# A change to a kernel

A Trainium2 kernel in raw Bass. Each change is traced through the code before it is run; then its result is given, and at the end why.

## The reference

~~~python
import jax, jax.numpy as jnp
from jax import lax
import numpy as np
D_MODEL = 1024
BATCH = 1
SEQ = 256
DEPTH = 2
N_MEM = 256
POOL_WINDOWS = (2, 4, 8, 16)
N_POOL_GROUPS = 4
POOL_WIDTH = D_MODEL // 2
POOL_GROUP = POOL_WIDTH // N_POOL_GROUPS
CONV_WIDTH = D_MODEL // 2
CONV_K = 3
N_XHEADS = 4
XHEAD_DIM = D_MODEL // N_XHEADS
D_FF = 2816
N_EXPERTS = 8
TOP_K = 2
D_FF_EXPERT = 3584
EPS = 1e-6
N_DENSE = (DEPTH + 1) // 2
N_MOE = DEPTH // 2
IN_WIDTH = POOL_WIDTH + 3 * CONV_WIDTH + 2 * D_MODEL
kernel_name = "hybrid_pool_shortconv_xattn_moe"
def rmsnorm(x, g):
    xf = x.astype(jnp.float32)
    y = xf * lax.rsqrt(jnp.mean(xf * xf, axis=-1, keepdims=True) + EPS)
    return (y * g.astype(jnp.float32)).astype(x.dtype)
def pool_mixer(u, w_group, scale):
    s = u.shape[1]
    uf = u.astype(jnp.float32)
    pos1 = jnp.arange(1, s + 1, dtype=jnp.float32)[None, :, None]
    outs = []
    for g, w in enumerate(POOL_WINDOWS):
        ug = uf[..., g * POOL_GROUP:(g + 1) * POOL_GROUP]
        cs = jnp.cumsum(ug, axis=1)
        lag = jnp.pad(cs, ((0, 0), (w, 0), (0, 0)))[:, :s]
        mean = (cs - lag) / jnp.minimum(pos1, float(w))
        outs.append(mean - ug)
    p = jnp.stack(outs, axis=2).astype(u.dtype)
    y = jnp.einsum('bsgc,gcd->bsgd', p, w_group)
    return y.reshape(u.shape) * scale
def short_conv(z, conv_w):
    s = z.shape[1]
    zp = jnp.pad(z, ((0, 0), (CONV_K - 1, 0), (0, 0)))
    y = conv_w[0] * zp[:, 0:s]
    for k in range(1, CONV_K):
        y = y + conv_w[k] * zp[:, k:k + s]
    return y
def cross_attention(h, mem_n, wq, wk, wv, wo):
    b, s, _ = h.shape
    m = mem_n.shape[1]
    q = (h @ wq).reshape(b, s, N_XHEADS, XHEAD_DIM)
    k = (mem_n @ wk).reshape(b, m, N_XHEADS, XHEAD_DIM)
    v = (mem_n @ wv).reshape(b, m, N_XHEADS, XHEAD_DIM)
    sc = jnp.einsum('bshd,bmhd->bhsm', q, k).astype(jnp.float32) * (XHEAD_DIM ** -0.5)
    p = jax.nn.softmax(sc, axis=-1).astype(v.dtype)
    o = jnp.einsum('bhsm,bmhd->bshd', p, v).reshape(b, s, D_MODEL)
    return o @ wo
def swiglu(h, wg, wu, wd):
    return (jax.nn.silu(h @ wg) * (h @ wu)) @ wd
def moe_ffn(h, w_router, wg, wu, wd):
    b, s, d = h.shape
    hf = h.reshape(b * s, d)
    logits = (hf @ w_router).astype(jnp.float32)
    topv, topi = lax.top_k(logits, TOP_K)
    wts = jax.nn.softmax(topv, axis=-1)
    gate = jnp.sum(jax.nn.one_hot(topi, N_EXPERTS, dtype=jnp.float32) * wts[..., None], axis=1)
    out = jnp.zeros_like(hf)
    for e in range(N_EXPERTS):
        out = out + gate[:, e:e + 1].astype(hf.dtype) * swiglu(hf, wg[e], wu[e], wd[e])
    return out.reshape(b, s, d)
def setup_inputs(seed: int = 0) -> dict:
    key = jax.random.key(seed)
    ks = jax.random.split(key, 32)
    f32 = jnp.float32
    def nrm(k, shape, fan_in):
        return jax.random.normal(k, shape, f32) * (fan_in ** -0.5)
    def gain(k, shape):
        return 1.0 + 0.05 * jax.random.normal(k, shape, f32)
    return {
        "x": jax.random.normal(ks[0], (BATCH, SEQ, D_MODEL), f32),
        "mem": jax.random.normal(ks[1], (BATCH, N_MEM, D_MODEL), f32),
        "g_mix": gain(ks[2], (DEPTH, D_MODEL)),
        "w_in": nrm(ks[3], (DEPTH, D_MODEL, IN_WIDTH), D_MODEL),
        "w_pool_group": nrm(ks[4], (DEPTH, N_POOL_GROUPS, POOL_GROUP, POOL_GROUP), POOL_GROUP),
        "pool_scale": gain(ks[5], (DEPTH, POOL_WIDTH)),
        "w_pool_out": nrm(ks[6], (DEPTH, POOL_WIDTH, D_MODEL), POOL_WIDTH),
        "conv_w": nrm(ks[7], (DEPTH, CONV_K, CONV_WIDTH), CONV_K),
        "w_conv_out": nrm(ks[8], (DEPTH, CONV_WIDTH, D_MODEL), CONV_WIDTH),
        "w_mix_out": nrm(ks[9], (DEPTH, D_MODEL, D_MODEL), D_MODEL),
        "g_xattn": gain(ks[10], (DEPTH, D_MODEL)),
        "g_mem": gain(ks[11], (DEPTH, D_MODEL)),
        "w_xq": nrm(ks[12], (DEPTH, D_MODEL, D_MODEL), D_MODEL),
        "w_xk": nrm(ks[13], (DEPTH, D_MODEL, D_MODEL), D_MODEL),
        "w_xv": nrm(ks[14], (DEPTH, D_MODEL, D_MODEL), D_MODEL),
        "w_xo": nrm(ks[15], (DEPTH, D_MODEL, D_MODEL), D_MODEL),
        "g_ffn": gain(ks[16], (DEPTH, D_MODEL)),
        "w_ff_gate": nrm(ks[17], (N_DENSE, D_MODEL, D_FF), D_MODEL),
        "w_ff_up": nrm(ks[18], (N_DENSE, D_MODEL, D_FF), D_MODEL),
        "w_ff_down": nrm(ks[19], (N_DENSE, D_FF, D_MODEL), D_FF),
        "w_router": nrm(ks[20], (N_MOE, D_MODEL, N_EXPERTS), D_MODEL),
        "w_e_gate": nrm(ks[21], (N_MOE, N_EXPERTS, D_MODEL, D_FF_EXPERT), D_MODEL),
        "w_e_up": nrm(ks[22], (N_MOE, N_EXPERTS, D_MODEL, D_FF_EXPERT), D_MODEL),
        "w_e_down": nrm(ks[23], (N_MOE, N_EXPERTS, D_FF_EXPERT, D_MODEL), D_FF_EXPERT),
        "g_final": gain(ks[24], (D_MODEL,)),
    }
def reference(x, mem, g_mix, w_in, w_pool_group, pool_scale, w_pool_out, conv_w, w_conv_out, w_mix_out,
              g_xattn, g_mem, w_xq, w_xk, w_xv, w_xo, g_ffn, w_ff_gate, w_ff_up, w_ff_down,
              w_router, w_e_gate, w_e_up, w_e_down, g_final):
    o_c = POOL_WIDTH
    o_b = o_c + CONV_WIDTH
    o_u = o_b + CONV_WIDTH
    o_g = o_u + CONV_WIDTH
    for l in range(DEPTH):
        h = rmsnorm(x, g_mix[l])
        z = h @ w_in[l]
        u_pool = z[..., :o_c]
        c_gate = z[..., o_c:o_b]
        b_gate = z[..., o_b:o_u]
        u_conv = z[..., o_u:o_g]
        gates = jax.nn.sigmoid(z[..., o_g:].astype(jnp.float32)).astype(x.dtype)
        y_pool = pool_mixer(u_pool, w_pool_group[l], pool_scale[l]) @ w_pool_out[l]
        y_conv = (b_gate * short_conv(c_gate * u_conv, conv_w[l])) @ w_conv_out[l]
        merged = gates[..., :D_MODEL] * y_pool + gates[..., D_MODEL:] * y_conv
        x = x + merged @ w_mix_out[l]
        h = rmsnorm(x, g_xattn[l])
        mem_n = rmsnorm(mem, g_mem[l])
        x = x + cross_attention(h, mem_n, w_xq[l], w_xk[l], w_xv[l], w_xo[l])
        h = rmsnorm(x, g_ffn[l])
        if l % 2 == 0:
            i = l // 2
            x = x + swiglu(h, w_ff_gate[i], w_ff_up[i], w_ff_down[i])
        else:
            i = l // 2
            x = x + moe_ffn(h, w_router[i], w_e_gate[i], w_e_up[i], w_e_down[i])
    return rmsnorm(x, g_final)
_drawn_inputs = setup_inputs
def setup_inputs(seed=0):
    import zlib
    import numpy as np
    out = dict(_drawn_inputs(seed))
    spreads = {}
    factors = {'g_xattn': 3.273, 'g_mem': 2.887}
    for name, (base, spread) in spreads.items():
        noise = np.random.default_rng([zlib.crc32(name.encode()), seed]).standard_normal(out[name].shape)
        drawn = base * np.exp(spread * noise) if base else spread * noise
        out[name] = __import__('jax').numpy.asarray(drawn.astype(out[name].dtype))
    for name, factor in factors.items():
        out[name] = (out[name] * factor).astype(out[name].dtype)
    return out
~~~

## The kernel

This version passes the check below. Parts that the changes do not touch are left out, as marked.

~~~python
import concourse.bass as bass
from concourse import mybir
F32 = mybir.dt.float32
F32R = mybir.dt.float32r
I32 = mybir.dt.int32
ALU = mybir.AluOpType
ACT = mybir.ActivationFunctionType
AX_X = mybir.AxisListType.X
P = 128
EPS = 1e-6
UNIT = 2048
RAW = 6
SPL = 3
SG = 3
CAP = 32 * SG
LOW = 32 * (SG - 1)
BIG = 3.0e38
HP = P // 2
QP = P // 4
FIRST = 7
# ... lines 21 to 24 left out
ROUNDS = 2
def trunk(nc, a, out):
    SEQ, D = a["x"].shape[1:]
    DEPTH = a["w_in"].shape[0]
    NT, KD = SEQ // P, D // P
    HALF = D // 2
    NG = HALF // P
    DFF = a["w_ff_gate"].shape[2]
    NE, DFE = a["w_e_gate"].shape[1], a["w_e_gate"].shape[3]
    NH = 4
    HD = D // NH
    C = 512
    WIDE = (512, 384)
    OVER = ROUNDS * NE
    COLS = NE - 1 + OVER + 1
    WINDOWS = (2, 4, 8, 16)
    PAD = max(WINDOWS)
    CK = a["conv_w"].shape[1]
    FH = DFF // 2
# ... lines 44 to 49 stand in the diff
        for k in range(0, kts, per):
            units.append((w, k, min(per, kts - k), col, cols))
    def add_square(w, chunks=(0, 1)):
# ... lines 53 to 79 left out
    U0 = len(units)
# ... lines 81 to 87 left out
    place_of = {}
    def place(name, shape, dt, where=None):
        size = 4
        for s in shape[1:]:
            size *= s
        if where is None:
            where = at["top"]
            at["top"] += (size + 63) // 64 * 64
        place_of[name] = where
        return nc.alloc_sbuf_tensor_at(name, shape, dt, offset=where)
# ... lines 98 to 102 left out
    kT = place("kT", [P, KD, SEQ], F32)
# ... lines 104 to 118 left out
    ring, ring_end = moe_top + 8192, at["top"]
    ident = place("ident", [P, P], F32)
# ... lines 121 to 127 left out
    rstd = place("rstd", [P, NORMS, NT], F32)
    mhalf = place("minus_half", [P, NT], F32)
    mx = place("max_s", [P, DEPTH, NH, NT], F32)
# ... lines 131 to 137 stand in the diff
    xm = place("mem_norm", [P, NT, D], F32, sc + 24576)
    rows = place("const_rows", [P, P], F32, sc + 8192)
    cg = place("c_gateT", [P, NG, SEQ], F32, sc)
    bg = place("b_gateT", [P, NG, SEQ], F32, sc + 4096)
    up = place("u_pool_pad", [P, NG, PAD + SEQ], F32, sc + 8192)
# ... lines 143 to 152 left out
    hg = place("h_tok", [P, NT, D], F32, place_of["kT"])
    m0 = moe_top
    def moe(name, shape, dt, region):
        t = place(name, shape, dt, region[0])
        n = 4
        for s in shape[1:]:
            n *= s
        region[0] += (n + 63) // 64 * 64
        assert region[0] <= region[1], name
        return t
    work = [m0, m0 + 6144]
    fixed = [m0 + 6144, m0 + 8192]
    small = [place_of["w_group"], place_of["w_group"] + 2048]
# ... lines 166 to 172 stand in the diff
    ones = moe("ones", [P, P], F32, fixed)
    wr2 = moe("w_rout_parts", [P, KD, 2 * NE], F32R, fixed)
    rev = moe("rev_index", [P, NT, NE], F32, small)
    rt = [moe(f"route{i}", [P, NT, NE], F32, small) for i in range(6)]
    rc = [moe(f"route_c{i}", [P, NT], F32, small) for i in range(9)]
    lgt = moe("logits", [P, NT, NE], F32, small)
    pos = moe("rank", [P, NT, NE], F32, small)
    gate = moe("gate", [P, NT, NE], F32, small)
    posv = moe("rank_of_visit", [P, NT, COLS], F32, small)
    gatev = moe("gate_of_visit", [P, NT, COLS], F32, small)
    above, within = [moe(f"rank_{n}", [P, NT, NE], F32, small) for n in ("above", "within")]
# ... lines 184 to 186 left out
    e_iota = moe("expert_iota", [P, NE], F32, tables)
    rank_of = moe("rank_of_visit_no", [P, NE], F32, tables)
    by_load = moe("rank_by_load", [P, NE], F32, tables)
    eid = moe("expert_of_visit", [P, NE], I32, tables)
    nvis = moe("last_visit", [P, 1], I32, tables)
    gc = moe("gate_slot", [P, 1], F32, tables)
    first_silu = moe("first_silu", [P, 1], F32, tables)
# ... lines 194 to 204 stand in the diff
    TURN = len(order)
    order += [("gate", 1, k) for k in range(4, KD)] + [("up", 1, k) for k in range(KD)]
    order += [("down", 0, k) for k in range(2, 8)] + [("down", 1, k) for k in range(4)]
    BODY = len(order)
    def first_of(w, g):
        return order.index((w, g, 0))
# ... lines 211 to 222 left out
    def covered(i):
        other = range(TURN, BODY) if i < TURN else range(TURN)
        return max(n for n in other if span[n][0] < span[i][1])
    names = """const_loaded mem_loaded mem_t1_loaded x_loaded wpg_loaded wrt_loaded gbc_loaded setup_done
        consts_done consts_used hi_ready lo_ready unit_used sumsq_ready rstd_ready xn_ready tp_done hi_evac
# ... lines 228 to 235 stand in the diff
        ctx.enter_context(nc.sbuf_tensor("arena", [P, arena_size // 4], F32))
        ps = ctx.enter_context(nc.psum_tensor("ps", [P, 8, 512], F32))
        s = {n: ctx.enter_context(nc.semaphore(n)) for n in names}
        raw_loaded = [ctx.enter_context(nc.semaphore(f"raw_loaded{i}")) for i in range(RAW)]
        moe_loaded = [ctx.enter_context(nc.semaphore(f"moe_loaded{i}")) for i in range(BODY)]
# ... lines 241 to 247 left out
        def bank(b):
            return ps[:, b, :]
# ... lines 250 to 254 left out
            return t[:, 0:nk * nn].rearrange("p (k n) -> p k n", k=nk)
        def cols(ap, c):
# ... lines 257 to 264 stand in the diff
        def groups_of(v):
            return SG - 1 if isinstance(v, int) and v in LIGHT else SG
        def landed(v):
            return every(v, 16, 16)
# ... lines 269 to 274 left out
        with nc.Block() as block:
            @block.sync
            def _(sp):
                def load_unit(u):
                    w, k, nk, col, nn = units[u]
                    if u >= RAW:
                        sp.wait_ge(s["lo_ready"], u - RAW + 1)
# ... lines 282 to 285 left out
                sp.dma_start(xm[:, 0, :], mem_rows[:, 0, :]).then_inc(s["mem_loaded"], 16)
                sp.dma_start(xm[:, 1:, :], mem_rows[:, 1:, :]).then_inc(s["mem_t1_loaded"], 16)
# ... lines 288 to 296 left out
                sp.dma_start(x[:], a["x"][0].rearrange("(t p) d -> p t d", p=P)).then_inc(s["x_loaded"], 16)
                load_unit(2)
# ... lines 299 to 304 stand in the diff
                        sp.dma_start(xm[:], mem_rows).then_inc(s["mem_loaded"], 16)
                        sp.wait_ge(s["group_done"], 1)
                        sp.dma_start(wpg[:], a["w_pool_group"][1].rearrange("g c d -> c g d")).then_inc(s["wpg_loaded"], 16)
                    load_unit(u)
                sp.wait_ge(s["merged_ready"], 2 * DEPTH)
                sp.dma_start(gbc[:], a["g_ffn"][1:2, :].broadcast_to([P, D])).then_inc(s["gbc_loaded"], 16)
                def load_expert_unit(i, e):
                    w, g, k = order[i]
                    if w == "down":
                        r, n = WIDE[g] // P, words(i) // D
                        q, part = divmod(k, r // n)
                        r0 = 4 * WIDE[0] * g + q * WIDE[g]
                        src = a["w_e_down"][0][bass.ds(e, 1), r0:r0 + WIDE[g], :].rearrange("e (p r) n -> p (e r) n", r=r)
                        src = src[:, part * n:(part + 1) * n, :]
                        dst = unit_t[i][:].rearrange("p (r n) -> p r n", n=D)
                    else:
                        c0 = 4 * WIDE[0] * g
                        src = a["w_e_" + w][0][bass.ds(e, 1), k * P:(k + 1) * P, c0:c0 + 4 * WIDE[g]].rearrange("e p n -> p e n")
                        dst = unit_t[i][:].rearrange("p (r n) -> p r n", r=1)
                    sp.dma_start(dst, src).then_inc(moe_loaded[i], 16)
# ... lines 325 to 333 stand in the diff
                        sp.wait_ge(s["unit_used"], mix_start[-1])
                    elif 3 <= block < 7:
                        sp.wait_ge(s["lo_ready"], U0 - RAW + block - 3 + 1)
                    elif block == 7:
                        sp.wait_ge(s["scores_done"], NH * DEPTH)
                    elif block == 8:
                        sp.wait_ge(s["o_done"], NH * DEPTH)
                    elif 12 <= block < 14:
                        sp.wait_ge(s["lo_ready"], U0 - 2 + block - 12 + 1)
                    elif 14 <= block < 20:
                        sp.wait_ge(s["unit_used"], U0 - SPL + (block - 14) // 2 + 1)
                    elif block == 20:
                        sp.wait_ge(s["unit_used"], U0)
                left = 0
                for i in range(TURN):
# ... lines 349 to 351 left out
                    load_expert_unit(i, FIRST)
                for i in range(TURN, BODY):
                    ring_wait(i, 0)
# ... lines 355 to 369 stand in the diff
            def _(pool):
                chain = [0]
                def link(ins):
                    chain[0] += 1
                    ins.then_inc(s["pool_chain"], 1)
                    pool.wait_ge(s["pool_chain"], chain[0])
                link(pool.memset(ident[:], 0.0))
                link(pool.affine_select(out=ident[:], in_=ident[:], compare_op=ALU.not_equal, fill=1.0, base=0,
                                        pattern=[[-1, P]], channel_multiplier=1))
                link(pool.memset(mhalf[:], -0.5))
                link(pool.iota(inv[:, :, :], pattern=[[0, NG], [1, PAD]], base=1, channel_multiplier=0,
# ... lines 381 to 386 stand in the diff
                    pool.wait_ge(s["sumsq_ready"], parts)
                    link(pool.tensor_tensor(sst[:, n, 0, :], ss[:, n, 0, :], ss[:, n, 1, :], ALU.add))
                    link(pool.tensor_scalar(sst[:, n, 1, :], sst[:, n, 0, :], 1.0 / D, EPS, ALU.mult, ALU.add))
                    pool.tensor_tensor(rstd[:, n, :], sst[:, n, 1, :], mhalf[:], ALU.pow).then_inc(s["rstd_ready"], 1)
                def pads(u_first):
                    pool.wait_ge(s["unit_used"], u_first + 1)
# ... lines 393 to 404 left out
                link(pool.iota(rev[:, :, :], pattern=[[0, NT], [-1, NE]], base=NE, channel_multiplier=0,
                               allow_small_or_imprecise_dtypes=True))
# ... lines 407 to 412 stand in the diff
                          allow_small_or_imprecise_dtypes=True)
                for v, r in enumerate(RANK_OF_VISIT):
                    link(pool.memset(rank_of[:, v:v + 1], float(r)))
                root(7, 32)
                def over_e(r):
                    return r.unsqueeze(1).to_broadcast([P, NE, NE])
                less, at_visit, prod = table
                count, key, cap, eidf, over, any_over, none_over = row
# ... lines 421 to 429 left out
                def total(dst, m):
                    link(pool.tensor_tensor(m[:, :, 0:4], m[:, :, 0:4], m[:, :, 4:8], ALU.add))
                    link(pool.tensor_tensor(m[:, :, 0:2], m[:, :, 0:2], m[:, :, 2:4], ALU.add))
                    link(pool.tensor_tensor(dst, m[:, :, 0], m[:, :, 1], ALU.add))
# ... lines 434 to 462 left out
                pool.wait_ge(s["s_ready"], 1)
# ... lines 464 to 466 left out
                for t in range(NT):
                    per_visit(posv[:, t, 0:NE], within[:, t, :])
                fill_columns(posv, float(CAP), above[:]).then_inc(s["table_ready"], 1)
                pool.wait_ge(s["gate_ready"], 1)
# ... lines 471 to 476 stand in the diff
                def copy(dst, src, scale=1.0):
                    return act.activation(dst, src, ACT.Copy, scale=scale)
                def split_to(u):
                    while p.u <= min(u, U0 - 1):
                        n = p.u
                        act.wait_ge(raw_loaded[n % RAW], 16 * (n // RAW + 1))
                        if n >= SPL:
                            act.wait_ge(s["unit_used"], n - SPL + 1)
                        size = units[n][2] * units[n][4]
                        copy(whi[n % SPL][:, 0:size], raw[n % RAW][:, 0:size]).then_inc(s["hi_ready"], 1)
# ... lines 487 to 504 left out
                def evac_norm(dst, row, lo=0, hi=KD // 2):
                    for kk in range(lo, hi):
                        act.wait_ge(s["tp_done"], p.q + 1)
                        src = bank(6 + p.q % 2).rearrange("p (k t) -> p k t", k=2)
# ... lines 509 to 548 left out
                for l in range(DEPTH):
# ... lines 550 to 659 left out
                    if l == 0:
# ... lines 661 to 667 left out
                        for f in range(2):
                            for i, (c0, n) in enumerate(FCH):
# ... lines 670 to 678 left out
                                copy(Fh[:, 4 * i:4 * i + nf, :], st2[i % 2][:, 0:nf, :]).then_inc(s["hi_evac"], 1)
# ... lines 680 to 689 left out
                        copy(cols(vv, 0), pair(p.c).rearrange("p (t n) -> p t n", t=NT)).then_inc(pair_free[p.c % 3], 1)
                        p.c += 1
                def gathered(v):
# ... lines 693 to 715 stand in the diff
                def act_t_copy(g, v, n_groups):
                    w = n_groups * WIDE[g]
                    act.wait_ge(s["t_done"], every(v, NG2, g + 1))
# ... lines 719 to 725 stand in the diff
                act.wait_ge(s["sel_ready"], 1)
                act.activation(rc[3][:], rc[2][:], ACT.Exp).then_inc(s["exp2_done"], 1)
                act.activation(first_silu[:], mhalf[:, 0:1], ACT.Silu)
                gathered(0)
                act.wait_ge(s["zero_done"], 1)
# ... lines 731 to 734 left out
                last = act.value_load(nvis[0:1, 0:1], min_val=NE - 1, max_val=NE - 1 + OVER)
# ... lines 736 to 740 left out
            def _(dve):
                p = At()
                chain = [0]
                def link(ins):
                    chain[0] += 1
                    ins.then_inc(s["dve_chain"], 1)
                    dve.wait_ge(s["dve_chain"], chain[0])
# ... lines 748 to 989 left out
                def first_max(src, top, hot, tmp, r):
                    link(dve.tensor_reduce(top[:], src, AX_X, ALU.max))
                    for t in range(NT):
                        last = dve.scalar_tensor_tensor(out=tmp[:, t, :], in0=src[:, t, :], scalar=top[:, t:t + 1],
# ... lines 994 to 996 left out
                    for t in range(NT):
                        last = dve.tensor_scalar(hot[:, t, :], rev[:, t, :], r[:, t:t + 1], None, ALU.is_equal)
                    link(last)
                first_max(lg, rc[0], rt[0], rt[1], rc[4])
                link(dve.scalar_tensor_tensor(out=rt[2][:], in0=rt[0][:], scalar=-BIG, in1=lg, op0=ALU.mult, op1=ALU.add))
                first_max(rt[2][:], rc[1], rt[3], rt[1], rc[5])
                dve.tensor_tensor(rt[4][:], rt[0][:], rt[3][:], ALU.add).then_inc(s["hot_ready"], 1)
# ... lines 1004 to 1036 stand in the diff
                    n = WIDE[g]
                    dve.wait_ge(s["unit_used"], every(v, BODY, U0 + end_of("up", g)))
                    dve.wait_ge(s["silu_ready"], every(v, NG2, g + 1))
# ... lines 1040 to 1068 stand in the diff
                link(dve.reciprocal(rc[5][:], rc[4][:]))
                link(dve.tensor_tensor(rc[6][:], rc[3][:], rc[5][:], ALU.mult))
                for t in range(NT):
                    last = dve.tensor_scalar(rt[5][:, t, :], rt[3][:, t, :], rc[6][:, t:t + 1], None, ALU.mult)
# ... lines 1073 to 1080 left out
                last = dve.value_load(nvis[0:1, 0:1], min_val=NE - 1, max_val=NE - 1 + OVER)
# ... lines 1082 to 1085 left out
            def _(pe):
# ... lines 1087 to 1093 left out
                def chunk_t(n_units, xs, ready, between=None):
                    take_pair()
                    o = tiles_of(p.c)
                    for j in range(n_units):
# ... lines 1098 to 1100 left out
                        for k in range(nk):
                            ready(k0 + k)
                            for d in range(nn // P):
                                for n, (wi, xi) in enumerate(PASSES):
                                    first = j == 0 and k == 0 and n == 0
                                    last = j == n_units - 1 and k == nk - 1 and n == 2
# ... lines 1107 to 1346 left out
                pe.matmul(bank(1)[:, 0:2 * NE], ones[:], both, start=True, stop=True).then_inc(s["count_done"], 1)
                def gather(n):
                    pe.wait_ge(s["s_ready"], n)
                    for k in range(KD):
                        o = bank(3 + k // 4)[:, (k % 4) * P:(k % 4 + 1) * P]
                        for t in range(NT):
                            ins = pe.matmul(o, hg[:, t, k * P:(k + 1) * P], S[:, t, :], start=t == 0, stop=t == NT - 1)
                        if k % 4 == 3:
                            ins.then_inc(s["g_done"], 1)
                def unit_landed(i, v):
                    pe.wait_ge(moe_loaded[i], landed(v))
                def gate_up(i, v, n_groups):
                    w_name, g, k = order[i]
                    n = WIDE[g]
                    b0 = 3 if w_name == "up" else 0
# ... lines 1362 to 1369 stand in the diff
                    if w_name == "gate" and g == 0 and k % 4 == 0:
                        pe.wait_ge(s[f"he{k // 4}_ready"], every(v, 1, 1))
# ... lines 1372 to 1376 left out
                    ins.then_inc(s["unit_used"], 1)
                def act_t_(g, v, n_groups):
                    pe.wait_ge(s["act_ready"], every(v, NG2, g + 1))
# ... lines 1380 to 1382 left out
                    ins.then_inc(s["t_done"], 1)
                def down(i, v, n_groups):
                    _, g, part = order[i]
# ... lines 1386 to 1391 stand in the diff
                    for k in range(n):
                        for h in range(n_groups):
                            lhs = aT[g][:, h * r + b0 + k, q0 * QP:(q0 + 1) * QP]
                            for q in range(4):
                                ins = pe.matmul(o[q * QP:(q + 1) * QP, h * 256:(h + 1) * 256], lhs,
                                                w[:, k, q * 256:(q + 1) * 256],
# ... lines 1398 to 1439 stand in the diff
                    visit(v)
                visit(last, groups_of(NE - 1), more=False)
        PIECES = [(c, t) for t in range(NT) for c in range(2)]
        with nc.Block() as block:
            @block.scalar
            def _(act):
                used = groups_of(NE - 1) * QP
# ... lines 1447 to 1449 left out
                ins.then_inc(s["tail_y32"], 1)
                for c, done in enumerate(("tail_y32", "tail_y32d")):
                    act.wait_ge(s[done], 1)
                    act.activation(yh[0:used, c * C:(c + 1) * C], y32[0:used, c * C:(c + 1) * C], ACT.Copy, scale=gc[0:used, 0:1]
                                   ).then_inc(s["tail_y"], 1)
                for n, (c, t) in enumerate(PIECES):
                    act.wait_ge(s["tail_x"], n + 1)
                    act.activation(xn[:, t, c * C:(c + 1) * C], x[:, t, c * C:(c + 1) * C], ACT.Square,
                                   accum_out=ss[:, 8, c, t:t + 1]).then_inc(s["tail_ss"], 1)
# ... lines 1459 to 1462 left out
            def _(dve):
                used = groups_of(NE - 1) * QP
# ... lines 1465 to 1473 left out
                for n, (c, t) in enumerate(PIECES):
                    dve.wait_ge(s["tail_sc"], n + 1)
                    xs = x[:, t, c * C:(c + 1) * C]
                    dve.tensor_tensor(xs, xs, bank(n), ALU.add).then_inc(s["tail_x"], 1)
# ... lines 1478 to 1526 left out
~~~

## The check

Each version is built for the chip and then run in the instruction-level simulator with its race detector on. The run must end, and the outputs must be finite and agree with the reference within bounds. A version can fail by a data race, a semaphore race, a deadlock, NaN or inf, wrong values, a read of memory that it has not written, or a refusal by the build. The simulator fills memory that was never written with NaN and refuses most reads of bytes that still belong to an earlier tile.

## Change 1, to the kernel above

~~~diff
--- before.py
+++ after.py
@@ -44,6 +44,10 @@
     FT = FH // P
     FCH = [(c, min(C, FH - c)) for c in range(0, FH, C)]
     assert NT == 2 and KD == 8 and NG == 4 and DEPTH == 2 and FH % P == 0 and DFE == 4 * sum(WIDE)
+    h_rows_dram = nc.dram_tensor("h_by_visit", [COLS * CAP, D], F32, kind="Internal").ap()
+    y_rows_dram = nc.dram_tensor("y_by_visit", [COLS * CAP, D], F32, kind="Internal").ap()
+    h_visit = h_rows_dram.rearrange("(v r) d -> v r d", r=CAP)
+    y_visit = y_rows_dram.rearrange("(v r) d -> v r d", r=CAP)
     units = []
     def add_units(w, kts, col, cols):
         per = UNIT // cols if cols == C else 4
@@ -131,7 +135,7 @@
     nmx = place("neg_max", [P, DEPTH, NH, NT], F32)
     sm = place("sum_s", [P, DEPTH, NH, NT], F32)
     rs = place("rsum_s", [P, DEPTH, NH, NT], F32)
-    place("act_tok1", [P, C], F32)
+    zeros = place("act_tok1", [P, C], F32)
     assert at["top"] <= nc.sbuf_usable_end, (at["top"], nc.sbuf_usable_end)
     arena_size = at["top"] - nc.sbuf_base
     xn = place("x_norm", [P, NT, D], F32, sc)
@@ -166,7 +170,8 @@
     tables = [place_of["act_tok1"], place_of["act_tok1"] + 2048]
     late = [place_of["a_hi"], place_of["a_hi"] + 8192]
     act_t = moe("act_tok", [P, SG * WIDE[0]], F32, work)
-    y32 = place("y_slots", [P, D], F32, m0)
+    hrow = place("h_slot_rows", [P, D], F32, place_of["kT"])
+    y32 = place("y_slots", [P, D], F32, place_of["kT"] + 4096)
     gbc = place("g_rows", [P, D], F32, m0)
     iota = moe("iota_slots", [P, P], F32, fixed)
     tri = moe("strict_upper", [P, P], F32, fixed)
@@ -194,11 +199,20 @@
     he = moe("h_slots", [P, KD, CAP], F32, late)
     S = moe("sel_tok", [P, NT, P], F32, late)
     ST = moe("sel_slot", [P, SEQ], F32R, late)
+    visit_no, visit_of, own_row, over_row = [moe(f"row_part{i}", [P, NE], F32, late) for i in range(4)]
+    row_in, row_over = [moe(f"row_of_pick{i}", [P, NT, NE], F32, late) for i in range(2)]
+    row_of = moe("row_of", [P, 2, NT], F32, late)
+    before_last = moe("before_last", [P, 2, NT], F32, late)
+    pick_gate = moe("gate_of_pick", [P, 2, NT], F32, late)
+    h_row = moe("h_row_index", [P, 2, NT], I32, late)
+    y_row = moe("y_row_index", [P, 2, NT], I32, late)
     yh = place("y_hi", [P, D], F32R, place_of["mem_hi"])
     yl = place("y_lo", [P, D], F32R, place_of["mem_hi"] + 4096)
     aT = [place("actT", [P, SG * WIDE[0] // P, P], F32, place_of["mem_lo"]),
           place("actT_end", [P, SG * WIDE[1] // P, P], F32, m0)]
     gfin = place("g_final_rows", [P, D], F32, ring)
+    picked = place("y_of_pick", [P, 2, NT, D], F32, ring + 6144)
+    PICKED_UNIT = 25
     order = []
     order += [("gate", 0, k) for k in range(KD)] + [("up", 0, k) for k in range(KD)]
     order += [("gate", 1, k) for k in range(4)] + [("down", 0, k) for k in range(2)]
@@ -228,8 +242,8 @@
         pads_ready pooled_ready group_done conv_ready yc_ready merged_f merged_ready scores_done max_ready
         exp_done probs_ready o_done o_ready ff_ready dve_chain pool_chain wrh_ready wrl_ready
         x_half count_done hg_ready logits_done hot_ready gatev_ready sel_ready rank_done exp2_done visits_ready count_ready eid_ready table_ready gate_ready
-        zero_done t_done g_done sc_done ts_done silu_ready he0_ready he1_ready yact_done ydve_done yhi_ready act_ready
-        actT_ready y_ready xadd_done st_ready s_ready tail_y32 tail_y32d tail_y tail_yl tail_sc tail_x tail_ss tail_r
+        zero_done h_zeroed h_stored h_loaded y_stored row_done picked_loaded pick_ready t_done g_done ts_done silu_ready he0_ready he1_ready yact_done ydve_done act_ready
+        actT_ready st_ready s_ready last_s_ready tail_y32 tail_y32d tail_y tail_yl tail_sc tail_x tail_ss tail_r
         tail_xg tail_o tail_o1 gfin_loaded stored""".split()
     import contextlib
     with contextlib.ExitStack() as ctx:
@@ -257,8 +271,8 @@
             return ap[:, :, c * C:(c + 1) * C]
         NG2 = len(WIDE)
         T_AFTER = (end_of("up", 0) + 1, end_of("up", 1) + 1)
-        SCATTER_AFTER, SCATTER_BANKS = 2, (3, 4, 6, 7)
-        ST_AFTER = first_of("up", 0) - 1
+        ST_AFTER = first_of("up", 1) - 1
+        Y_AFTER = TURN + 3
         GATHER_AFTER = BODY - 2
         def every(v, per, n):
             return v * per + n
@@ -299,6 +313,10 @@
                 load_unit(3)
                 sp.dma_start(wpg[:], a["w_pool_group"][0].rearrange("g c d -> c g d")).then_inc(s["wpg_loaded"], 16)
                 sp.dma_start(wrt[:], a["w_router"][0].rearrange("(k p) e -> p k e", p=P)).then_inc(s["wrt_loaded"], 16)
+                sp.wait_ge(s["setup_done"], 1)
+                for v in (NE - 1, COLS - 1):
+                    sp.dma_start(h_visit[v, 0:LOW, :].rearrange("r (c n) -> (r c) n", n=C), zeros[:]).then_inc(s["h_zeroed"], 16)
+                sp.dma_start(y_visit[COLS - 1, 0:LOW, :].rearrange("r (c n) -> (r c) n", n=C), zeros[:]).then_inc(s["y_stored"], 16)
                 for u in range(4, U0):
                     if u == q_start[0] + 4:
                         sp.wait_ge(s["merged_ready"], 2)
@@ -325,9 +343,24 @@
                 def ring_wait(i, v):
                     n = covered(i) - (BODY if i < TURN else 0)
                     sp.wait_ge(s["unit_used"], every(v, BODY, U0 + n + 1))
-                def load(e, v):
+                def load_rows(v, n_groups):
+                    sp.wait_ge(s["h_stored"], 16 * 2 * NT)
+                    n = n_groups * QP
+                    src = h_visit[bass.ds(v, 1), 0:n, :].rearrange("v r d -> r (v d)")
+                    sp.dma_start(hrow[0:n, :], src).then_inc(s["h_loaded"], 16)
+                def store_rows(v, n_groups):
+                    for done in ("yact_done", "ydve_done"):
+                        sp.wait_ge(s[done], every(v, 1, 0))
+                    n = n_groups * QP
+                    dst = y_visit[bass.ds(v - 1, 1), 0:n, :].rearrange("v r d -> r (v d)")
+                    sp.dma_start(dst, y32[0:n, :]).then_inc(s["y_stored"], 16)
+                def load(e, v, n_groups=SG, after_groups=SG):
                     for i in range(BODY):
                         ring_wait(i, v)
+                        if i == 0:
+                            load_rows(v, n_groups)
+                        elif i == Y_AFTER:
+                            store_rows(v, after_groups)
                         load_expert_unit(i, e)
                 def trunk_left(block):
                     if block == 1:
@@ -355,15 +388,17 @@
                     load_expert_unit(i, FIRST)
                 sp.wait_ge(s["eid_ready"], 1)
                 for v in range(1, NE - 1):
-                    load(sp.value_load(eid[0:1, v:v + 1], min_val=0, max_val=NE - 1), v)
+                    load(sp.value_load(eid[0:1, v:v + 1], min_val=0, max_val=NE - 1), v,
+                         groups_of(v), groups_of(v - 1))
                 sp.wait_ge(s["visits_ready"], 1)
                 last = sp.value_load(nvis[0:1, 0:1], min_val=NE - 1, max_val=NE - 1 + OVER)
                 with sp.If(last > NE - 1):
                     for r in range(ROUNDS):
                         with sp.Fori(0, NE) as e:
                             load(e, e + (NE - 1 + r * NE))
-                load(sp.value_load(eid[0:1, NE - 1:NE], min_val=0, max_val=NE - 1), last)
-                sp.wait_ge(s["unit_used"], every(last, BODY, U0 + TURN + 1))
+                load(sp.value_load(eid[0:1, NE - 1:NE], min_val=0, max_val=NE - 1), last, groups_of(NE - 1))
+                sp.wait_ge(s["unit_used"], every(last, BODY, U0 + PICKED_UNIT + 1))
+                sp.wait_ge(s["y_stored"], every(last, 16, 16))
                 sp.dma_start(gfin[:], a["g_final"].rearrange("(a d) -> a d", a=1).broadcast_to([P, D])
                              ).then_inc(s["gfin_loaded"], 16)
             @block.gpsimd
@@ -381,6 +416,7 @@
                                allow_small_or_imprecise_dtypes=True))
                 for g, w in enumerate(WINDOWS):
                     link(pool.tensor_scalar(inv[:, g, :], inv[:, g, :], float(w), None, ALU.min))
+                link(pool.memset(zeros[:], 0.0))
                 pool.memset(rows[ROWS:, :], 0.0).then_inc(s["setup_done"], 1)
                 pool.wait_ge(s["setup_done"], 1)
                 def root(n, parts):
@@ -407,6 +443,8 @@
                 link(pool.memset(ones[:], 1.0))
                 link(pool.affine_select(out=tri[:], in_=ones[:], compare_op=ALU.is_gt, fill=0.0, base=0,
                                         pattern=[[1, P]], channel_multiplier=-1))
+                pool.wait_ge(s["h_zeroed"], 16 * 2)
+                pool.wait_ge(s["y_stored"], 16)
                 pool.memset(iota[:, CAP:], -float(NE * SEQ))
                 pool.memset(gc[:], 0.0).then_inc(s["setup_done"], 1)
                 pool.iota(e_iota[:, :], pattern=[[1, NE]], base=0, channel_multiplier=0,
@@ -471,6 +509,53 @@
                 for t in range(NT):
                     per_visit(gatev[:, t, 0:NE], gate[:, t, :])
                 fill_columns(gatev, 0.0, gate[:]).then_inc(s["gatev_ready"], 1)
+                pool.wait_ge(s["gatev_ready"], 1)
+                def over_t(r):
+                    return r[:].unsqueeze(1).to_broadcast([P, NT, NE])
+                link(pool.tensor_copy(visit_no[:], e_iota[:]))
+                link(pool.tensor_scalar(visit_no[:, NE - 1:NE], any_over[:, 0:1], float(OVER), float(NE - 1), ALU.mult, ALU.add))
+                link(pool.tensor_tensor(prod[:], at_visit[:].rearrange("p v e -> p e v"), over_e(visit_no[:]), ALU.mult))
+                total(visit_of[:], prod)
+                link(pool.tensor_scalar(own_row[:], visit_of[:], float(CAP), -1.0, ALU.mult, ALU.add))
+                link(pool.tensor_scalar(over_row[:], e_iota[:], float(CAP), float((NE - 1) * CAP - 1), ALU.mult, ALU.add))
+                link(pool.tensor_scalar(row_over[:], above[:], float(CAP), float((NE - 1) * CAP), ALU.is_gt, ALU.mult))
+                link(pool.tensor_tensor(row_over[:], row_over[:], above[:], ALU.add))
+                link(pool.tensor_tensor(row_over[:], row_over[:], over_t(over_row), ALU.add))
+                link(pool.tensor_tensor(row_in[:], pos[:], over_t(own_row), ALU.add))
+                link(pool.tensor_tensor(row_over[:], row_over[:], row_in[:], ALU.subtract))
+                link(pool.tensor_scalar(within[:], above[:], 0.0, None, ALU.is_gt))
+                link(pool.tensor_tensor(row_over[:], row_over[:], within[:], ALU.mult))
+                link(pool.tensor_tensor(row_in[:], row_in[:], row_over[:], ALU.add))
+                for c, hot in enumerate((rt[0], rt[3])):
+                    link(pool.tensor_tensor(row_over[:], row_in[:], hot[:], ALU.mult))
+                    for n in (4, 2):
+                        link(pool.tensor_tensor(row_over[:, :, 0:n], row_over[:, :, 0:n], row_over[:, :, n:2 * n], ALU.add))
+                    link(pool.tensor_tensor(row_of[:, c, :], row_over[:, :, 0], row_over[:, :, 1], ALU.add))
+                pool.tensor_copy(h_row[:], row_of[:]).then_inc(s["row_done"], 1)
+                pool.wait_ge(s["row_done"], 1)
+                for c in range(2):
+                    for t in range(NT):
+                        pool.indirect_dma_start(h_rows_dram[:, :], bass.IndirectOffsetOnAxis(ap=h_row[:, c, t:t + 1], axis=0),
+                                                hg[:, t, :], None).then_inc(s["h_stored"], 16)
+                link(pool.tensor_scalar(key[:, 0:1], visit_no[:, NE - 1:NE], float(CAP), None, ALU.mult))
+                flat_row = row_of[:].rearrange("p c t -> p (c t)")
+                link(pool.tensor_tensor(before_last[:].rearrange("p c t -> p (c t)"), flat_row,
+                                        key[:, 0:1].to_broadcast([P, 2 * NT]), ALU.subtract))
+                link(pool.tensor_scalar(before_last[:], before_last[:], 0.0, None, ALU.is_lt))
+                for c, g in enumerate((rc[5], rc[6])):
+                    link(pool.tensor_tensor(pick_gate[:, c, :], g[:], before_last[:, c, :], ALU.mult))
+                no_row = float((COLS - 1) * CAP)
+                link(pool.tensor_scalar(row_of[:], row_of[:], no_row, None, ALU.subtract))
+                link(pool.tensor_tensor(row_of[:], row_of[:], before_last[:], ALU.mult))
+                link(pool.tensor_scalar(row_of[:], row_of[:], no_row, None, ALU.add))
+                pool.wait_ge(s["gfin_loaded"], 16)
+                pool.tensor_copy(y_row[:], row_of[:]).then_inc(s["row_done"], 1)
+                pool.wait_ge(s["row_done"], 2)
+                for c in range(2):
+                    for t in range(NT):
+                        pool.indirect_dma_start(picked[:, c, t, :], None, y_rows_dram[:, :],
+                                                bass.IndirectOffsetOnAxis(ap=y_row[:, c, t:t + 1], axis=0)
+                                                ).then_inc(s["picked_loaded"], 16)
             @block.scalar
             def _(act):
                 p = At()
@@ -693,23 +778,19 @@
                     act.wait_ge(s["g_done"], every(v, 2, 1))
                     copy(he[:, 0:4, :], bank(3).rearrange("p (k c) -> p k c", c=P)[:, :, 0:CAP]
                          ).then_inc(s["he0_ready"], 1)
-                def y_hi(v, n_groups):
-                    used = n_groups * QP
+                def y_out(v, n_groups):
                     act.wait_ge(s["unit_used"], every(v, BODY, U0))
+                    if not isinstance(v, int) or v > 1:
+                        act.wait_ge(s["y_stored"], every(v, 16, 0))
                     for q in range(2):
                         for g in range(n_groups):
                             ins = copy(y_rows(g, q), y_piece(g, q))
                     ins.then_inc(s["yact_done"], 1)
-                    for c, done in enumerate(("yact_done", "ydve_done")):
-                        act.wait_ge(s[done], every(v, 1, 1))
-                        copy(yh[0:used, c * C:(c + 1) * C], y32[0:used, c * C:(c + 1) * C], gc[0:used, 0:1]).then_inc(s["yhi_ready"], 1)
                 def silu(g, v, n_groups):
                     n = WIDE[g]
                     act.wait_ge(s["unit_used"], every(v, BODY, U0 + end_of("gate", g)))
                     if g:
                         act.wait_ge(s["t_done"], every(v, NG2, g))
-                    else:
-                        act.wait_ge(s["y_ready"], every(v, 2, 2))
                     act.activation(act_t[:, 0:n_groups * n].rearrange("p (h b c) -> p h b c", h=n_groups, c=P),
                                    ps[:, 0:n_groups, 0:n].rearrange("p h (c b) -> p h b c", c=P), ACT.Silu
                                    ).then_inc(s["silu_ready"], 1)
@@ -719,7 +800,8 @@
                     copy(aT[g][:].rearrange("p f c -> p (f c)")[:, 0:w],
                          ps[:, 3:6, :].rearrange("p a b -> p (a b)")[:, 0:w]).then_inc(s["actT_ready"], 1)
                 def visit(v, n_groups=SG, after_groups=SG):
-                    y_hi(v, after_groups)
+                    if not isinstance(v, int) or v:
+                        y_out(v, after_groups)
                     for g in range(NG2):
                         silu(g, v, n_groups)
                         act_t_copy(g, v, n_groups)
@@ -1004,33 +1086,24 @@
                 h_rows(1)
                 link(dve.tensor_tensor(rc[8][:], rc[1][:], rc[0][:], ALU.subtract))
                 dve.tensor_tensor(rc[2][:], rc[8][:], rstd[:, NORMS - 2, :], ALU.mult).then_inc(s["sel_ready"], 1)
-                def select(n, ranks):
+                def select(n, ranks, ready):
                     for t in range(NT):
                         ins = dve.tensor_scalar(S[:, t, :], iota[:], ranks[:, t, n], None, ALU.is_equal)
-                    ins.then_inc(s["s_ready"], 1)
+                    ins.then_inc(s[ready], 1)
                 def gathered(v):
                     dve.wait_ge(s["g_done"], every(v, 2, 2))
                     dve.tensor_copy(he[:, 4:, :], bank(4).rearrange("p (k c) -> p k c", c=P)[:, :, 0:CAP]
                                     ).then_inc(s["he1_ready"], 1)
-                def y_lo(v, n_groups):
-                    used = n_groups * QP
+                def y_out(v, n_groups):
                     dve.wait_ge(s["unit_used"], every(v, BODY, U0))
+                    if not isinstance(v, int) or v > 1:
+                        dve.wait_ge(s["y_stored"], every(v, 16, 0))
                     for q in range(2, 4):
                         for g in range(n_groups):
                             ins = dve.tensor_copy(y_rows(g, q), y_piece(g, q))
                     ins.then_inc(s["ydve_done"], 1)
-                    for c in range(2):
-                        cc = slice(c * C, (c + 1) * C)
-                        dve.wait_ge(s["yhi_ready"], every(v, 2, c + 1))
-                        dve.scalar_tensor_tensor(out=yl[0:used, cc], in0=y32[0:used, cc], scalar=gc[0:used, 0:1],
-                                                 in1=yh[0:used, cc].bitcast(F32), op0=ALU.mult, op1=ALU.subtract).then_inc(s["y_ready"], 1)
-                def add_piece(n, v):
-                    dve.wait_ge(s["sc_done"], every(v, 4, n + 1))
-                    t, c = n // 2, n % 2
-                    xs = x[:, t, c * C:(c + 1) * C]
-                    dve.tensor_tensor(xs, xs, bank(SCATTER_BANKS[n]), ALU.add).then_inc(s["xadd_done"], 1)
-                def slot_rows(v):
-                    dve.wait_ge(s["ts_done"], every(v, 1, 1))
+                def slot_rows():
+                    dve.wait_ge(s["ts_done"], 1)
                     dve.tensor_copy(ST[:], bank(5)[:, 0:SEQ])
                     dve.tensor_copy(gc[:], bank(5)[:, SEQ:SEQ + 1]).then_inc(s["st_ready"], 1)
                 def act_rows(g, v, n_groups):
@@ -1040,29 +1113,39 @@
                     rows_ = act_t[:, 0:n_groups * n].rearrange("p (h b c) -> p h b c", h=n_groups, c=P)
                     dve.tensor_tensor(rows_, rows_, ps[:, 3:3 + n_groups, 0:n].rearrange("p h (c b) -> p h b c", c=P),
                                       ALU.mult).then_inc(s["act_ready"], 1)
+                def add_picked():
+                    dve.wait_ge(s["row_done"], 2)
+                    dve.wait_ge(s["picked_loaded"], 16 * 2 * NT)
+                    for c in range(2):
+                        for t in range(NT):
+                            last_add = dve.scalar_tensor_tensor(out=x[:, t, :], in0=picked[:, c, t, :], scalar=pick_gate[:, c, t:t + 1],
+                                                                in1=x[:, t, :], op0=ALU.mult, op1=ALU.add)
+                        link(last_add)
                 def visit(v, n_groups=SG, after_groups=SG, more=True):
-                    y_lo(v, after_groups)
-                    for n in range(4):
-                        add_piece(n, v)
-                    slot_rows(v)
+                    if not isinstance(v, int) or v:
+                        y_out(v, after_groups)
+                    if not more:
+                        dve.wait_ge(s["table_ready"], 1)
+                        select(bass.ds(v, 1), posv, "last_s_ready")
                     act_rows(0, v, n_groups)
-                    if more:
-                        dve.wait_ge(s["table_ready"], 1)
-                        select(bass.ds(every(v, 1, 1), 1), posv)
+                    if not more:
+                        slot_rows()
                     act_rows(1, v, n_groups)
                     if more:
                         gathered(every(v, 1, 1))
+                    else:
+                        add_picked()
                 dve.wait_ge(s["rank_done"], 1)
                 rk = bank(0)[:, 0:NT * NE].rearrange("p (t e) -> p t e", t=NT)
                 link(dve.scalar_tensor_tensor(out=pos[:], in0=rk, scalar=1.0, in1=rt[4][:], op0=ALU.add,
                                               op1=ALU.mult))
-                select(slice(FIRST, FIRST + 1), pos)
+                select(slice(FIRST, FIRST + 1), pos, "s_ready")
                 dve.wait_ge(s["count_done"], 1)
                 dve.tensor_copy(rt[1][:], bank(1)[:, 0:NT * NE].rearrange("p (t e) -> p t e", t=NT)
                                 ).then_inc(s["count_ready"], 1)
                 for y in (yh, yl):
-                    dve.memset(y[CAP:, :].bitcast(F32), 0.0)
-                dve.memset(ps[:, 6:8, :], 0.0).then_inc(s["zero_done"], 1)
+                    ins = dve.memset(y[LOW:, :].bitcast(F32), 0.0)
+                ins.then_inc(s["zero_done"], 1)
                 gathered(0)
                 dve.wait_ge(s["exp2_done"], 1)
                 link(dve.tensor_scalar(rc[4][:], rc[3][:], 1.0, None, ALU.add))
@@ -1362,8 +1445,7 @@
                     if k == 0 and w_name == "gate" and g:
                         pe.wait_ge(s["silu_ready"], every(v, NG2, g))
                     elif k == 0 and w_name == "up" and g == 0:
-                        pe.wait_ge(s["xadd_done"], every(v, 4, 4))
-                        pe.wait_ge(s["st_ready"], every(v, 1, 1))
+                        pe.wait_ge(s["he1_ready"], every(v, 1, 1))
                     elif k == 0 and w_name == "up":
                         pe.wait_ge(s["actT_ready"], every(v, NG2, g))
                     unit_landed(i, v)
@@ -1386,6 +1468,9 @@
                     r, n = WIDE[g] // P, words(i) // D
                     q0, b0 = divmod(part * n, r)
                     pe.wait_ge(s["actT_ready"], every(v, NG2, g + 1))
+                    if g == 0 and part == 0:
+                        for done in ("yact_done", "ydve_done"):
+                            pe.wait_ge(s[done], every(v, 1, 0))
                     unit_landed(i, v)
                     w = unit_t[i][:].rearrange("p (r n) -> p r n", n=D)
                     o = ps[:, 6:8, :].rearrange("p a b -> p (a b)")
@@ -1398,42 +1483,42 @@
                                                 start=g == 0 and part == 0 and k == 0 and h % 2 == 0,
                                                 stop=i == BODY - 1 and k == n - 1, skip_group_check=True)
                     ins.then_inc(s["unit_used"], 1)
-                def scatter(v):
-                    pe.wait_ge(s["he1_ready"], every(v, 1, 1))
-                    pe.wait_ge(s["y_ready"], every(v, 2, 2))
-                    for n, b in enumerate(SCATTER_BANKS):
-                        t, c = n // 2, n % 2
-                        for m, y in enumerate((yh, yl)):
-                            ins = pe.matmul(bank(b), ST[:, t * P:(t + 1) * P], y[:, c * C:(c + 1) * C],
-                                            start=m == 0, stop=m == 1)
-                        ins.then_inc(s["sc_done"], 1)
                 def slot_t(v):
                     pe.wait_ge(s["gatev_ready"], 1)
+                    pe.wait_ge(s["last_s_ready"], 1)
                     for t in range(NT):
                         pe.transpose(bank(5)[:, t * P:(t + 1) * P], S[:, t, :], ident[:])
                     for t in range(NT):
                         ins = pe.matmul(bank(5)[:, SEQ:SEQ + 1], S[:, t, :],
-                                        gatev[:, t, bass.ds(every(v, 1, 0), 1)], start=t == 0, stop=t == NT - 1)
+                                        gatev[:, t, bass.ds(v, 1)], start=t == 0, stop=t == NT - 1)
                     ins.then_inc(s["ts_done"], 1)
+                def rows_t(v, n_groups):
+                    pe.wait_ge(s["h_loaded"], every(v, 16, 0))
+                    n = n_groups * QP
+                    for k in range(KD):
+                        o = bank(3 + k // 4)[:, (k % 4) * P:(k % 4) * P + n]
+                        ins = pe.transpose(o, hrow[0:n, k * P:(k + 1) * P], ident[0:n, 0:n])
+                        if k % 4 == 3:
+                            ins.then_inc(s["g_done"], 1)
                 keep_clock(4)
                 pe.wait_ge(s["hg_ready"], NT)
                 gather(1)
                 pe.wait_ge(s["zero_done"], 1)
                 pe.wait_ge(s["count_ready"], 1)
-                def visit(v, n_groups=SG, more=True):
+                def visit(v, n_groups=SG, next_groups=SG, more=True):
                     for i in range(BODY):
+                        if i == ST_AFTER + 1 and not more:
+                            pe.wait_ge(s["st_ready"], 1)
                         (down if order[i][0] == "down" else gate_up)(i, v, n_groups)
-                        if i == SCATTER_AFTER:
-                            scatter(v)
-                        if i == ST_AFTER:
+                        if i == ST_AFTER and not more:
                             slot_t(v)
                         for g in range(NG2):
                             if i == T_AFTER[g]:
                                 act_t_(g, v, n_groups)
                         if more and i == GATHER_AFTER:
-                            gather(every(v, 1, 2))
+                            rows_t(every(v, 1, 1), next_groups)
                 for v in range(STEADY):
-                    visit(v, groups_of(v))
+                    visit(v, groups_of(v), groups_of(v + 1))
                 pe.wait_ge(s["visits_ready"], 1)
                 last = pe.value_load(nvis[0:1, 0:1], min_val=NE - 1, max_val=NE - 1 + OVER)
                 with pe.Fori(STEADY, last) as v:
~~~

### Trace

1. The hunks in order.
 - DRAM scratch `h_rows_dram` and `y_rows_dram`, 24 × 96 rows (COLS = 7 + 16 + 1).
 - `act_tok1` is named `zeros`.
 - `hrow` and `y32` move to `kT` and `kT` + 4096.
 - New small tiles go in `late`, and `picked` at `ring` + 6144.
 - New semaphores; `ST_AFTER` and `Y_AFTER` change.
 - SP: zero stores, `load_rows`, `store_rows`, a later `gfin` load.
 - Pool: zero memset, row arithmetic, four scatters, four gathers.
 - ACT and DVE: `y_out` replaces the per-visit split and scatter; `add_picked` is added; `select` runs once before the visits and then, like `slot_rows`, on the last visit only.
 - PE: `rows_t` replaces `gather` after the first; `scatter` goes.

2. Space in `late` (8192 bytes): `he` 3072, `S` 1024, `ST` 1024, four rows 256, two row tensors 128, five 16-byte tiles at 64 each 320. The sum is 5824, so it fits. The tiles in `kT` and the ring add nothing to the top.

3. Zero stores. Pool links `memset(zeros)`, then `setup_done` reaches 1, then SP issues. `h_visit[v, 0:LOW]` as (64·2) × 512 matches 128 × 512. The tables share `zeros`; Pool waits for `h_zeroed` 32 and `y_stored` 16, both full counts, before `e_iota`. Closed.

4. Do row numbers hit the right slots? `own_row` = 96·visit − 1 and `pos` is 1-based, so the first token of visit 3 gets row 288. Overflow of expert e: 96·e + 671 + `above`, so `above` = 1 gives (7+e)·96. In round two `above` = 97 adds 672: 96·e + 1440 = (15+e)·96. Correct. The last expert gets 7 or 16 + 7 = 23. Each pick has its own row, so the Trainium skill's warning on duplicate scatter indices is not met. The fold takes 8 to 4 to 2 to 1.

5. `hg` and the tiles over it. `hrow` is `hg[:, 0]` and `y32` is `hg[:, 1]`. `load_rows(1)` waits for `h_stored` 64, all four scatters, and `ring_wait(0, 1)` for a unit of visit 0, after PE's `gather(1)`. `y_out(1)` has no direct wait on the scatters. It waits for unit_used = U0 + BODY. PE's `rows_t(1)`, after unit BODY − 2, waits for `h_loaded` 16, which followed `h_stored` 64; unit BODY − 1 comes later. That orders it.

6. Counts of `y_stored`. The initial store gives 16 and `load(v)` adds 16, so it is 16(v+1) after `load(v)`. `y_out(2)` waits for 32, the store in `load(1)` included, the last reader of `y32`. A middle visit, v = 5, waits for 80, reached by `load(4)`. After last = 7 the wait is 128 = 16·8; for last = 23 it is 384 = 16·24. The loop covers 7 to 22. No later store can fill an earlier count, since each store from `load(2)` on waits on a `y_out` that waited for the one before, and the store in `load(1)` follows the scatters, which Pool issues after its wait for `y_stored` 16.

7. Can SP and PE block each other? BODY is 44 and TURN 22. `store_rows` at unit 25 waits for both done counts at v; those need the end of visit v − 1 and, after visit 1, the store in `load(v - 1)`, which SP issued earlier. PE's first down unit of visit v also waits for them, so banks 6 and 7 are drained before reuse. In visit 0 PE needs `h_loaded` 16 only at unit 42. SP reaches `load_rows(1)` once an early second-half unit is used. No cycle appears.

8. PE banks. `rows_t` writes banks 3 and 4 after unit 42; down group 1 already waited for `actT_ready`, so they are drained. Up group 0 waits for `he1_ready` v+1. A light visit writes 64 columns, while `gathered` copies 96 of each block. The extra columns were written earlier, and two groups use only 0 to 63. The bound `STEADY` is in left-out lines.

9. Last visit. `ST_AFTER` is 25. Bank 5 then held what the visit before left, copied before that visit's down units of group 1. DVE selects first, then `act_rows(0)`, then `slot_rows`; PE waits for `st_ready` at unit 26. `S` was last read in `gather(1)`. Closed.

10. `picked` spans ring bytes 6144 to 22528. Second-half units 22 to 25 take 6144 bytes each if packed from the ring start; their spans are left out. Then 23 to 25 hold `picked`, unit 22 holds `gfin`, and SP waits for unit 25. Pool waits for `gfin_loaded`, itself behind every `y_stored`, so the gathers read finished rows. Picks of the last visit read row 2208, zeroed, with gate 0.

11. Removed waits. `silu(0)` lost `y_ready`, which guarded `y32` at m0; `y32` has left m0. `aT[1]` there was read by visit v − 1, behind the unit count. The `ps` memset is gone; the first down matmul per bank and quadrant has `start`, and h = 1 overwrites cleared bits, as the Trainium skill's PSUM page states. `add_picked` links between its two passes and waits for `row_done` 2 and all 64 counts.

12. Who writes every row that `load_rows` reads? Only visits 7 and 23 are zeroed, rows 0 to 63. The 512 picks over eight experts average 64, and a visit may load 96 rows. So visits 1 to 6 probably read rows holding NaN. Does the NaN reach an output? In `rows_t` it becomes a column of `he` if the transpose moves data; as plain products with 0 it would spread over all slots. The Trainium skill describes a transpose mode with an identity operand and does not say what NaN does. Past it, a slot is an output row of gate, up and down, so its NaN stays there. It lands in a row of `y_rows_dram` that no pick names. The last visit, where the `yh`/`ST` product sums over slots, has zeroed rows, and `yh`/`yl` are cleared from LOW up. The containment holds if the transpose moves data and the simulator tolerates NaN in dead slots.

13. Weighing. Orders, counts, indices and space close. The riskiest new access is `hrow[0:n, :]` from partly unwritten `h_visit`. What closes it for outputs is the zeroing of `(NE - 1, COLS - 1)` and gathering only named rows. A stop on NaN on the way is the remaining danger; a pass is somewhat likelier.

Verdict before the run: it passes the check (chance of passing: 62 in 100).

### Result

The version produced NaN or inf.

~~~text
NonfiniteError: h_by_visit has 12288 nan elements, 18.75%
~~~

## Trying a fix

Step 12 found it, and step 13 accepted it. The 12288 NaN elements are 12 unwritten rows; 18.75% makes the read 64 rows, a `LIGHT` visit in `load_rows`, likely visit 1. Middle overflow visits have the same gap, so the repair zeroes every block of `h_rows_dram` before the scatters.

~~~diff
--- before.py
+++ after.py
@@ -315,6 +315,6 @@
                 sp.dma_start(wrt[:], a["w_router"][0].rearrange("(k p) e -> p k e", p=P)).then_inc(s["wrt_loaded"], 16)
                 sp.wait_ge(s["setup_done"], 1)
-                for v in (NE - 1, COLS - 1):
-                    sp.dma_start(h_visit[v, 0:LOW, :].rearrange("r (c n) -> (r c) n", n=C), zeros[:]).then_inc(s["h_zeroed"], 16)
+                for r in range(0, COLS * CAP, LOW):
+                    sp.dma_start(h_rows_dram[r:r + LOW, :].rearrange("r (c n) -> (r c) n", n=C), zeros[:]).then_inc(s["h_zeroed"], 16)
                 sp.dma_start(y_visit[COLS - 1, 0:LOW, :].rearrange("r (c n) -> (r c) n", n=C), zeros[:]).then_inc(s["y_stored"], 16)
                 for u in range(4, U0):
@@ -444,5 +444,5 @@
                 link(pool.affine_select(out=tri[:], in_=ones[:], compare_op=ALU.is_gt, fill=0.0, base=0,
                                         pattern=[[1, P]], channel_multiplier=-1))
-                pool.wait_ge(s["h_zeroed"], 16 * 2)
+                pool.wait_ge(s["h_zeroed"], 16 * (COLS * CAP // LOW))
                 pool.wait_ge(s["y_stored"], 16)
                 pool.memset(iota[:, CAP:], -float(NE * SEQ))
~~~

The table has 2304 rows, which 36 blocks of 64 cover exactly, each matching the 128 by 512 `zeros`. Pool waits for the full 576 before the scatters, so picks overwrite zeros and every `load_rows` reads finite rows. `y_stored` keeps its count. The remaining risks are a check of the whole `y_rows_dram` in the gathers, whose unused rows stay unwritten, and a fault in the ring spans or the left-out loop bounds. Chance of passing: 70 in 100.

The patched version passed the check.

The run confirms that zeroed slot rows close the NaN read; the patched version was not run on a chip. It cures the fault. That visit 1 was the one read rests on left-out lines, and the run does not settle it, nor whether an overflow visit ran. The cost is 36 stores to `h_rows_dram` where two stood, queued ahead of `load_unit(4)`. The one at r = 0 could go, since `load_rows` starts at visit 1.

## Why change 1 failed

The rule comes from the stated check: a row of DRAM scratch must be written before a fixed-size load reads it, whether or not an output uses it. `h_stored` orders the scatters before the load, so this is missing initialisation, not a race.

Before the change `gather` ran for every visit. It multiplied the fully written `hg` by `S`, and a slot without a pick has a column of zeros in `S`, so its column of `he` came out as 0.

On a chip these rows hold leftover bytes. The gathers name the rows of picks or the zeroed row 2208; whether a leftover NaN spreads through `pe.transpose` was not run.

The trace in hindsight. Step 12 found the gap and then dismissed it. It said that visits 1 to 6 "probably read rows holding NaN", but asked only "Does the NaN reach an output?" and closed on "the simulator tolerates NaN in dead slots". That tolerance was assumed. Under the check printed above the load itself was enough, and no PE behaviour mattered. Step 13 called it "the remaining danger" and still ranked it below a pass.

The comparison was available: `for v in (NE - 1, COLS - 1)` zeroes rows in two of 24 visits, while `load(...)` runs for v = 1 to 6 with at least 64 rows each. Six such loads all finite would need every one of those experts to fill its loaded rows. Steps 2, 4 and 6, on the bytes of `late`, the row numbers and the counts of `y_stored`, hold.

To carry over. When a change scatters data-dependent rows into new DRAM scratch and reads back fixed-size blocks, compare the rows zeroed with the rows read. Under this check an unwritten row fails at the read, even if no output uses it.
